# A change to a kernel

A Trainium2 kernel in Tile. Each change is traced through the code before it is run; then its result is given, and at the end why.

## The inputs

From the reference program:

~~~python
D_MODEL = 1024
BATCH = 1
SEQ = 256
DEPTH = 2
N_MIXERS = 4
RMS_EPS = 1e-6
ROPE_THETA = 500000.0
ROPE_FRACTION = 4
A_HEADS = 8
A_HEAD_DIM = D_MODEL // A_HEADS
MOBA_BLOCK = 256
MOBA_TOPK = 3
MOBA_QCHUNK = 16
B_HEADS = 8
B_HEAD_DIM = D_MODEL // (2 * B_HEADS)
B_QBLOCK = 128
SUBLN_EPS = 1e-5
C_WIDTH = D_MODEL
C_BLOCKS = 8
C_BLOCK_DIM = C_WIDTH // C_BLOCKS
C_CONV = 4
LRU_C = 8.0
D_HEADS = 4
D_QK_DIM = D_MODEL // D_HEADS
D_V_DIM = 2 * D_QK_DIM
RET_CHUNK = 128
RET_THETA = 10000.0
GN_EPS = 1e-5
D_FF = 2816
FFN_CONV = 3
kernel_name = "hybrid_moba_diffattn_rglru_retention_trunk"
~~~

The reference program's inputs, by name, type and shape:

~~~text
x: float32 [1, 256, 1024]
norm_mix_g: float32 [2, 1024]
norm_ffn_g: float32 [2, 1024]
norm_final_g: float32 [1024]
a_w_in: float32 [1, 1024, 3072]
a_w_out: float32 [1, 1024, 1024]
b_w_in: float32 [1, 1024, 3072]
b_w_out: float32 [1, 1024, 1024]
b_lam_q1: float32 [1, 64]
b_lam_k1: float32 [1, 64]
b_lam_q2: float32 [1, 64]
b_lam_k2: float32 [1, 64]
b_subln_g: float32 [1, 128]
c_w_in: float32 [0, 1024, 2048]
c_conv_w: float32 [0, 4, 1024]
c_conv_b: float32 [0, 1024]
c_w_a: float32 [0, 8, 128, 128]
c_b_a: float32 [0, 8, 128]
c_w_x: float32 [0, 8, 128, 128]
c_b_x: float32 [0, 8, 128]
c_lambda: float32 [0, 1024]
c_w_out: float32 [0, 1024, 1024]
d_w_in: float32 [0, 1024, 6144]
d_gn_g: float32 [0, 2048]
d_w_out: float32 [0, 2048, 1024]
ffn_w_in: float32 [2, 1024, 5632]
ffn_conv_w: float32 [2, 3, 2816]
ffn_conv_b: float32 [2, 2816]
ffn_w_out: float32 [2, 2816, 1024]
~~~

## The kernel

This version passes the check below.

~~~python
import math
from contextlib import ExitStack
import concourse.bass as bass
import concourse.tile as tile
from concourse import mybir
from concourse._compat import with_exitstack
from concourse.masks import make_identity
F32 = mybir.dt.float32
F32R = mybir.dt.float32r
AF = mybir.ActivationFunctionType
ALU = mybir.AluOpType
PSUM = bass.MemoryType.PSUM
D = 1024
S = 256
NT = S // 128
KT = D // 128
DEPTH = 2
D_FF = 2816
NP = D_FF // 256
RMS_EPS = 1e-6
SUBLN_EPS = 1e-5
LAM_INIT = 0.8 - 0.6 * math.exp(-0.3)
NEG = -1e30
CH = 2048
PER_LAYER = 16 + 3 * NP
ROT = (16, 8)
PRE = 10
@with_exitstack
def tile_trunk(
    ctx: ExitStack,
    tc: tile.TileContext,
    x: bass.AP,
    wts: bass.AP,
    gains: bass.AP,
    conv: bass.AP,
    lams: bass.AP,
    subln: bass.AP,
    rope: bass.AP,
    out: bass.AP,
):
    nc = tc.nc
    const = ctx.enter_context(tc.tile_pool(name="const", bufs=1))
    wpool = ctx.enter_context(tc.tile_pool(name="wpool", bufs=5))
    work = ctx.enter_context(tc.tile_pool(name="work", bufs=2))
    psum = ctx.enter_context(tc.tile_pool(name="psum", bufs=4, space=PSUM))
    ctx.enter_context(tc.manual_schedule())
    def acc():
        return psum.tile([128, 512], F32, name="acc")
    def wk():
        return psum.tile([128, 512], F32, name="wk")
    def arena(shape, dt=F32):
        t = work.tile([128, 1024], F32, name="arena", bufs=10)
        n = 1
        for s in shape:
            n *= s
        t = t[:, :n]
        if dt != F32:
            t = t.bitcast(dt)
        letters = "abcd"[:len(shape)]
        pat = f"p ({' '.join(letters)}) -> p {' '.join(letters)}"
        return t.rearrange(pat, **{c: s for c, s in zip(letters[:-1], shape[:-1])})
    h = [const.tile([128, D], F32, name=f"h{t}") for t in range(NT)]
    for i in range(2):
        nc.sync.dma_start(h[0][:, i * 512:(i + 1) * 512], x[0:128, i * 512:(i + 1) * 512])
    g_tiles = {}
    def load_gain(i):
        row = work.tile([1, D], F32, name="grow", bufs=1)
        nc.sync.dma_start(row, gains[i:i + 1, :])
        g_tiles[i] = work.tile([128, D], F32, name="gain", bufs=2)
        nc.gpsimd.partition_broadcast(g_tiles[i], row)
    cm05 = const.tile([128, 4], F32, name="cm05")
    nc.gpsimd.memset(cm05, -0.5)
    warm = const.tile([128, 4], F32, name="warm")
    nc.scalar.activation(warm, cm05, AF.Exp)
    ident = const.tile([128, 128], F32, name="ident")
    make_identity(nc, ident)
    load_gain(0)
    raws, WH, WL = {}, {}, {}
    n_chunks = DEPTH * PER_LAYER
    state = {"dma": 0, "split": 0}
    def dma_upto(n):
        while state["dma"] <= min(n, n_chunks - 1):
            c = state["dma"]
            r = wpool.tile([128, CH], F32, name="raw", bufs=3)
            if c < 2:
                for i in range(2):
                    nc.sync.dma_start(r[:, i * 1024:(i + 1) * 1024], wts[c, :, i * 1024:(i + 1) * 1024])
                    if c == 0 and i == 0:
                        nc.sync.dma_start(h[1], x[128:256, :])
            else:
                nc.sync.dma_start(r, wts[c])
            raws[c] = r
            state["dma"] += 1
    def split_upto(n):
        while state["split"] < min(n, 2 * n_chunks):
            c, i = divmod(state["split"], 2)
            if i == 0:
                dma_upto(c)
                WH[c] = wpool.tile([128, CH], F32R, name="wh")
                WL[c] = wpool.tile([128, CH], F32R, name="wl")
            s = slice(i * 1024, (i + 1) * 1024)
            r = raws[c][:, s]
            nc.scalar.copy(WH[c][:, s], r)
            nc.vector.tensor_tensor(WL[c][:, s], r, WH[c][:, s].bitcast(F32), op=ALU.subtract)
            state["split"] += 1
            if i == 1:
                raws.pop(c)
                dma_upto(c + 3)
    def pump(c):
        return [(2, lambda: split_upto(2 * c + 1)), (14, lambda: split_upto(2 * c + 2))]
    dma_upto(1)
    mask = const.tile([128, 384], F32, name="mask")
    nc.gpsimd.memset(mask, 0.0)
    for s in (0, 256):
        nc.gpsimd.affine_select(out=mask[:, s:s + 128], in_=mask[:, s:s + 128],
                                compare_op=ALU.is_ge, fill=NEG, base=0,
                                pattern=[[-1, 128]], channel_multiplier=1)
    rope_t = const.tile([128, 192], F32, name="rope")
    nc.sync.dma_start(rope_t, rope)
    conv_t = const.tile([128, DEPTH, 2 * NP, 4], F32, name="conv")
    nc.sync.dma_start(conv_t, conv)
    sub_t = const.tile([128, 1], F32, name="sub")
    nc.sync.dma_start(sub_t, subln)
    lam_t = const.tile([128, 4, 64], F32, name="lamv")
    nc.sync.dma_start(lam_t, bass.AP(tensor=lams.tensor, offset=lams.offset,
                                       ap=[[0, 128], [64, 4], [1, 64]]))
    nlam = const.tile([128, 1], F32, name="nlam")
    gs = const.tile([128, 1], F32, name="gs")
    def lam_setup():
        lp = work.tile([128, 64], F32, name="lp", bufs=1)
        ls = work.tile([128, 2], F32, name="ls", bufs=1)
        for i in range(2):
            nc.vector.tensor_tensor(lp, lam_t[:, 2 * i], lam_t[:, 2 * i + 1], op=ALU.mult)
            nc.vector.reduce_sum(ls[:, i:i + 1], lp, axis=mybir.AxisListType.X)
        le = work.tile([128, 2], F32, name="le", bufs=1)
        nc.scalar.activation(le, ls, AF.Exp)
        nc.vector.scalar_tensor_tensor(nlam, le[:, 1:2], -LAM_INIT, le[:, 0:1],
                                       op0=ALU.add, op1=ALU.subtract)
        nc.vector.tensor_scalar(gs, sub_t, 1.0 - LAM_INIT, None, op0=ALU.mult)
    xh = const.tile([128, NT, KT, 128], F32R, name="xh")
    xl = const.tile([128, NT, KT, 128], F32R, name="xl")
    st = {}
    def stats(t, i):
        if i == 0:
            st[t] = (work.tile([128, D], F32, name="hn"), work.tile([128, 4], F32, name="st"))
        hn, s = st[t]
        c = slice(i * 512, (i + 1) * 512)
        nc.scalar.activation(hn[:, c], h[t][:, c], AF.Square, scale=1.0 / 32.0,
                             accum_out=s[:, i:i + 1])
    def normalise(t, gi):
        hn, s = st[t]
        nc.vector.scalar_tensor_tensor(s[:, 2:3], s[:, 0:1], RMS_EPS, s[:, 1:2],
                                       op0=ALU.add, op1=ALU.add)
        nc.gpsimd.tensor_tensor(s[:, 3:4], s[:, 2:3], cm05[:, 0:1], op=ALU.pow)
        for i in range(2):
            c = slice(i * 512, (i + 1) * 512)
            nc.vector.scalar_tensor_tensor(hn[:, c], h[t][:, c], s[:, 3:4], g_tiles[gi][:, c],
                                           op0=ALU.mult, op1=ALU.mult)
    def norm_t(t, i):
        hn, _ = st[t]
        p = wk()
        for k in range(4):
            nc.tensor.transpose(p[:, k * 128:(k + 1) * 128],
                                hn[:, (4 * i + k) * 128:(4 * i + k + 1) * 128], ident)
        p = p.rearrange("p (k q) -> p k q", k=4)
        ks = slice(4 * i, 4 * i + 4)
        nc.scalar.copy(xh[:, t, ks], p)
        nc.vector.tensor_tensor(xl[:, t, ks], p, xh[:, t, ks].bitcast(F32), op=ALU.subtract)
    def mm(o, l, r, start, stop):
        return lambda: nc.tensor.matmul(o, l, r() if callable(r) else r, start=start, stop=stop)
    def passes(n, lh, ll, rh, rl):
        return ([(k, lh, rh) for k in range(n)] + [(k, lh, rl) for k in range(n)]
                + [(k, ll, rh) for k in range(n)])
    def run(main, smalls=()):
        n = len(main)
        at = {}
        for pos, f in smalls:
            at.setdefault(min(pos, n), []).append(f)
        for i in range(n + 1):
            for f in at.get(i, []):
                f()
            if i < n:
                main[i]()
    def proj(o, c0, t):
        r = []
        for ph in range(3):
            for k in range(KT):
                l = (xh, xh, xl)[ph][:, t, k]
                w = (WH, WL, WH)[ph][c0 + k // 4]
                r.append(mm(o, l, w[:, (k % 4) * 512:(k % 4 + 1) * 512],
                            ph == 0 and k == 0, ph == 2 and k == KT - 1))
        return r
    def proj_part(o, c, k0, t, first, last):
        r = []
        for ph in range(3):
            for k in (k0, k0 + 1):
                l = (xh, xh, xl)[ph][:, t, 4 * (c % 2) + k]
                w = (WH, WL, WH)[ph]
                r.append(mm(o, l, lambda w=w, k=k: w[c][:, k * 512:(k + 1) * 512], first and ph == 0 and k == k0,
                            last and ph == 2 and k == k0 + 1))
        return r
    def mixer(layer, base):
        hd = 128 if layer == 0 else 64
        nh = 512 // hd
        half = ROT[layer]
        scale = hd ** -0.5
        o0 = 0 if layer == 0 else 128
        cc = rope_t[:, o0:o0 + 4 * half].rearrange("p (t i e) -> p t i e", t=2, i=2)
        ss = rope_t[:, o0 + 4 * half:o0 + 8 * half].rearrange("p (t i e) -> p t i e", t=2, i=2)
        fill = {}
        tr = {}
        vs = {}
        pt = {}
        oT = {}
        rot = {}
        def evac_qk(p, kind, hf, t):
            pv = p.rearrange("p (n e) -> p n e", n=nh)
            q = work.tile([128, nh, hd], F32, name="qsb", bufs=3)
            pr = pv[:, :, :2 * half].rearrange("p n (i e) -> p n i e", i=2)
            t1 = work.tile([128, nh, 2, half], F32, name="rp1", bufs=1)
            t2 = work.tile([128, nh, 2, half], F32, name="rp2", bufs=1)
            nc.scalar.copy(q[:, :, 2 * half:], pv[:, :, 2 * half:])
            nc.vector.tensor_tensor(t1, pr, cc[:, t, None].to_broadcast([128, nh, 2, half]), op=ALU.mult)
            for i in range(2):
                nc.vector.tensor_tensor(t2[:, :, i], pr[:, :, 1 - i],
                                        ss[:, t, i, None].to_broadcast([128, nh, half]), op=ALU.mult)
            nc.vector.tensor_tensor(q[:, :, :2 * half].rearrange("p n (i e) -> p n i e", i=2),
                                    t1, t2, op=ALU.add)
            rot[kind, hf, t] = q
        def trans(kind, hf, t):
            q = rot.pop((kind, hf, t)).rearrange("p n e -> p (n e)")
            if t == 0:
                tr[kind, hf] = arena([NT, 4, 128])
            p = wk()
            for k in range(4):
                nc.tensor.transpose(p[:, k * 128:(k + 1) * 128], q[:, k * 128:(k + 1) * 128], ident)
            nc.scalar.copy(tr[kind, hf][:, t], p.rearrange("p (k q) -> p k q", k=4))
        def evac_v(p, hf, t):
            if t == 0:
                vs[hf] = arena([NT, 512])
            nc.scalar.copy(vs[hf][:, t], p)
        maps = 1 if layer == 0 else 2
        probs = {}
        def scores(hh):
            hf, hl = divmod(hh, 4)
            q, k = tr["q", hf], tr["k", hf]
            es = []
            sm = work.tile([128, 4, 2 * maps], F32, name="smx", bufs=3)
            for m in range(maps):
                r = slice(m * hd, (m + 1) * hd) if maps == 2 else slice(0, 128)
                p = wk()
                for b, (tq, tk) in enumerate(((0, 0), (1, 0), (1, 1))):
                    nc.tensor.matmul(p[:, b * 128:(b + 1) * 128], q[r, tq, hl], k[r, tk, hl],
                                     start=True, stop=True)
                s = work.tile([128, 384], F32, name="sc", bufs=4)
                for tq in range(2):
                    c = slice(0, 128) if tq == 0 else slice(128, 384)
                    i = 2 * m + tq
                    nc.vector.tensor_tensor_reduce(s[:, c], p[:, c], mask[:, c], 1.0, NEG,
                                                   op0=ALU.add, op1=ALU.max,
                                                   accum_out=sm[:, 0, i:i + 1])
                es.append(s)
            nc.vector.tensor_scalar(sm[:, 1], sm[:, 0], -scale, None, op0=ALU.mult)
            for m in range(maps):
                for tq in range(2):
                    c = slice(0, 128) if tq == 0 else slice(128, 384)
                    i = 2 * m + tq
                    nc.scalar.activation(es[m][:, c], es[m][:, c], AF.Exp, bias=sm[:, 1, i:i + 1],
                                         scale=scale, accum_out=sm[:, 2, i:i + 1])
            probs[hh] = (es, sm)
        def weigh(hh):
            es, sm = probs[hh]
            nc.vector.reciprocal(sm[:, 3], sm[:, 2])
            if maps == 2:
                nc.vector.tensor_scalar(sm[:, 3, 2:4], sm[:, 3, 2:4], nlam, None, op0=ALU.mult)
            for tq in range(2):
                c = slice(0, 128) if tq == 0 else slice(128, 384)
                if maps == 1:
                    nc.vector.tensor_scalar(es[0][:, c], es[0][:, c], sm[:, 3, tq:tq + 1], None,
                                            op0=ALU.mult)
                else:
                    nc.vector.tensor_scalar(es[1][:, c], es[1][:, c], sm[:, 3, 2 + tq:3 + tq], None,
                                            op0=ALU.mult)
                    nc.vector.scalar_tensor_tensor(es[0][:, c], es[0][:, c], sm[:, 3, tq:tq + 1],
                                                   es[1][:, c], op0=ALU.mult, op1=ALU.add)
        def trans_p(hh):
            es, _ = probs.pop(hh)
            if hh % 2 == 0:
                pt[hh // 2] = arena([2, 384])
            p = wk()
            for b in range(3):
                nc.tensor.transpose(p[:, b * 128:(b + 1) * 128], es[0][:, b * 128:(b + 1) * 128], ident)
            nc.scalar.copy(pt[hh // 2][:, hh % 2], p[:, :384])
        def oT_of(hf):
            if hf not in oT:
                oT[hf] = (arena([NT, 4, 128], F32R), arena([NT, 4, 128], F32R))
            return oT[hf]
        def av_a(pair):
            hf = pair // 2
            v = vs[hf]
            p = wk()
            for j in range(2):
                hl = (2 * pair + j) % 4
                P = pt[pair][:, j]
                vv = [v[:, t, hl * 128:(hl + 1) * 128] for t in range(2)]
                o = p[:, j * 256:(j + 1) * 256]
                nc.tensor.matmul(o[:, 0:128], vv[0], P[:, 0:128], start=True, stop=True)
                nc.tensor.matmul(o[:, 128:256], vv[0], P[:, 128:256], start=True, stop=False)
                nc.tensor.matmul(o[:, 128:256], vv[1], P[:, 256:384], start=False, stop=True)
            oh, ol = oT_of(hf)
            k = (2 * pair) % 4
            pv = p.rearrange("p (j t q) -> p t j q", j=2, t=2)
            nc.scalar.copy(oh[:, :, k:k + 2], pv)
            nc.vector.tensor_tensor(ol[:, :, k:k + 2], pv, oh[:, :, k:k + 2].bitcast(F32),
                                    op=ALU.subtract)
        on = {}
        def av_b(hf, t):
            v = vs[hf]
            p = wk()
            for hl in range(4):
                P = pt[2 * hf + hl // 2][:, hl % 2]
                vv = [v[:, i, hl * 128:(hl + 1) * 128] for i in range(2)]
                o = p[:, hl * 128:(hl + 1) * 128]
                if t == 0:
                    nc.tensor.matmul(o, P[:, 0:128], vv[0], start=True, stop=True)
                else:
                    nc.tensor.matmul(o, P[:, 128:256], vv[0], start=True, stop=False)
                    nc.tensor.matmul(o, P[:, 256:384], vv[1], start=False, stop=True)
            o = work.tile([128, 4, 128], F32, name="qsb", bufs=3)
            s = work.tile([128, 3, 4], F32, name="sub")
            nc.scalar.activation(o.rearrange("p n e -> p (n e)"), p, AF.Square, scale=128 ** -0.5)
            nc.vector.reduce_sum(s[:, 0], o, axis=mybir.AxisListType.X)
            nc.vector.tensor_scalar(s[:, 1], s[:, 0], SUBLN_EPS, None, op0=ALU.add)
            nc.gpsimd.tensor_tensor(s[:, 2], s[:, 1], cm05, op=ALU.pow)
            nc.vector.tensor_tensor(o, p.rearrange("p (n e) -> p n e", n=4),
                                    s[:, 2, :, None].to_broadcast([128, 4, 128]), op=ALU.mult)
            on[hf, t] = o
        def trans_o(hf, t):
            o = on.pop((hf, t))
            oh, ol = oT_of(hf)
            p = wk()
            for k in range(4):
                nc.tensor.transpose(p[:, k * 128:(k + 1) * 128], o[:, k], ident)
            pv = p.rearrange("p (k q) -> p k q", k=4)
            nc.scalar.activation(oh[:, t], pv, AF.Copy, scale=gs)
            nc.vector.scalar_tensor_tensor(ol[:, t], pv, gs, oh[:, t].bitcast(F32),
                                           op0=ALU.mult, op1=ALU.subtract)
        def ev(time, f, *a):
            sl = int(time)
            fill.setdefault(sl, []).append((int((time - sl) * 24), lambda: f(*a)))
        for i, kind in enumerate("qk"):
            for hf in range(2):
                for t in range(2):
                    ev(4 * hf + 2 * i + t + 1.7, trans, kind, hf, t)
        starts = ((5.05, 5.55, 6.05, 6.55, 9.05, 9.5, 10.0, 10.5) if layer == 0 else
                  (5.05, 6.0, 7.0, 8.0, 9.05, 9.7, 10.4, 11.05))
        for hh, s in enumerate(starts):
            ev(s, scores, hh)
            ev(s + 0.46, weigh, hh)
            ev(s + 0.92, trans_p, hh)
        if layer == 0:
            for i, s in enumerate((10.6, 11.0, 12.3, 12.6)):
                ev(s, av_a, i)
        else:
            for t in range(2):
                ev(10.35 + 0.3 * t, av_b, 0, t)
                ev(11.25 + 0.3 * t, trans_o, 0, t)
                ev(12.35 + 0.3 * t, av_b, 1, t)
                ev(13.25 + 0.3 * t, trans_o, 1, t)
        order = [("q", 0), ("k", 0), ("q", 1), ("k", 1), ("v", 0), ("v", 1)]
        slot = 0
        def evac(p, kind, hf, t):
            return lambda: evac_v(p, hf, t) if kind == "v" else evac_qk(p, kind, hf, t)
        if layer == 0:
            ps = [acc(), acc()]
            main = []
            for c in range(2):
                for t in range(2):
                    for k in (0, 2):
                        main += proj_part(ps[t], c, k, t, c == 0 and k == 0, c == 1 and k == 2)
            sm = [(12, lambda: norm_t(1, 0)), (12, lambda: norm_t(1, 1)),
                  (12, lambda: split_upto(4)), (18, lambda: split_upto(5)),
                  (24, lambda: split_upto(6)), (30, lambda: split_upto(7)),
                  (36, evac(ps[0], "q", 0, 0)), (37, lambda: split_upto(8)), (44, lambda: split_upto(9))]
            sm += [(p + 24, f) for p, f in fill.get(1, [])]
            run(main, sm)
            load_gain(1)
            fill.setdefault(2, []).insert(0, (0, evac(ps[1], "q", 0, 1)))
            fill[2].append((12, lam_setup))
        for i, (kind, hf) in enumerate(order):
            for t in range(2):
                if layer or slot > 1:
                    if slot == 0:
                        sm = [(17, lambda: norm_t(1, 0)), (21, lambda: norm_t(1, 1))]
                    else:
                        sm = fill.get(slot, [])
                    p = acc()
                    run(proj(p, base + 2 * i, t), pump(base + 2 * i + 3 + t) + sm)
                    if slot == 0:
                        load_gain(2 * layer + 1)
                    fill.setdefault(slot + 1, []).insert(0, (0, evac(p, kind, hf, t)))
                slot += 1
        b = base + 12
        po = {}
        def part(hf, t, n, lo):
            oh, ol = oT[lo]
            c = b + 2 * lo + n
            r = []
            for ph in range(3):
                for k in range(4):
                    r.append(mm(po[t, n], (oh, oh, ol)[ph][:, t, k],
                                (WH, WL, WH)[ph][c][:, k * 512:(k + 1) * 512],
                                lo == 0 and ph == 0 and k == 0, lo == 1 and ph == 2 and k == 3))
            return r
        for n in range(2):
            for t in range(2):
                po[t, n] = acc()
            run(part(0, 0, n, 0) + part(0, 1, n, 0), fill.get(slot, []) + pump(b + n + 4))
            slot += 1
        split_upto(2 * (b + 6) + 2)
        tail(lambda t: part(1, t, 0, 1), lambda t: part(1, t, 1, 1), po, 2 * layer + 1)
    def tail(m0, m1, po, gi):
        run(m0(0) + m1(0), [(12, lambda: add_h(0, 0, po[0, 0]))])
        add_h(0, 1, po[0, 1])
        normalise(0, gi)
        run(m0(1) + m1(1), [(12, lambda: add_h(1, 0, po[1, 0]))]
            + ([(16, lambda: norm_t(0, 0)), (20, lambda: norm_t(0, 1))] if gi < 2 * DEPTH else []))
        add_h(1, 1, po[1, 1])
        normalise(1, gi)
    def add_h(t, n, p):
        c = slice(n * 512, (n + 1) * 512)
        nc.vector.tensor_tensor(h[t][:, c], p, h[t][:, c], op=ALU.add)
        stats(t, n)
    def ffn(layer, base):
        gi = 2 * layer + 1
        def chunk(j, what):
            return base + 3 * j + (0, 1, 2)[what]
        G = {}
        def first_pair(t):
            p = acc()
            r = []
            for u in range(2):
                for ph in range(3):
                    for k in range(KT):
                        r.append(mm(p[:, u * 256:(u + 1) * 256], (xh, xh, xl)[ph][:, t, k],
                                    (WH, WL, WH)[ph][chunk_of[0, u]][:, k * 256:(k + 1) * 256],
                                    ph == 0 and k == 0, ph == 2 and k == KT - 1))
            return p, r
        def form_b(j, u):
            p = wk()
            c = chunk_of[j, u]
            r = []
            for b in range(2):
                for ph in range(3):
                    for k in range(KT):
                        w = (WH, WL, WH)[ph][c].rearrange("p (k b f) -> p k b f", k=KT, b=2)
                        r.append(mm(p[:, b * 256:(b + 1) * 256], w[:, k, b],
                                    (xh, xh, xl)[ph][:, :, k],
                                    ph == 0 and k == 0, ph == 2 and k == KT - 1))
            return p, r
        def post_gate(j, p):
            y = work.tile([128, 2, 256], F32, name="qsb", bufs=3)
            for b in range(2):
                cw = conv_t[:, layer, 2 * j + b]
                pb = p[:, b * 256:(b + 1) * 256]
                nc.scalar.activation(y[:, b], pb, AF.Identity, bias=cw[:, 3:4], scale=cw[:, 2:3])
                for s in (1, 2):
                    nc.vector.scalar_tensor_tensor(y[:, b, s:], pb[:, :256 - s], cw[:, 2 - s:3 - s],
                                                   y[:, b, s:], op0=ALU.mult, op1=ALU.add)
            nc.scalar.activation(y, y, AF.Silu)
            G[j] = y
        def post_up(j, p):
            y = G[j]
            nc.vector.tensor_tensor(y, y, p.rearrange("p (b q) -> p b q", b=2), op=ALU.mult)
            g = arena([2, 2, 256], F32R)
            nc.scalar.copy(g[:, 0], y)
            nc.vector.tensor_tensor(g[:, 1], y, g[:, 0].bitcast(F32), op=ALU.subtract)
            G[j] = g
        po = {}
        def outp(j, t, n):
            g = G[j]
            c = chunk_of[j, 2]
            r = []
            for ph in range(3):
                for k in range(2):
                    r.append(mm(po[t, n], g[:, (0, 0, 1)[ph], k, t * 128:(t + 1) * 128],
                                (WH, WL, WH)[ph][c][:, k * 1024 + n * 512:k * 1024 + (n + 1) * 512],
                                j == 0 and ph == 0 and k == 0, j == NP - 1 and ph == 2 and k == 1))
            return r
        seq = ffn_order()
        chunk_of = {key: base + i for i, key in enumerate(seq)}
        tok = {}
        tok[0], r = first_pair(0)
        run(r, [(36, lambda: norm_t(1, 0)), (41, lambda: norm_t(1, 1))])
        split_upto(2 * (base + 4) + 2)
        load_gain(gi + 1)
        pg = wk()
        pu = wk()
        def turn(t):
            for u, p in enumerate((pg, pu)):
                for b in range(2):
                    nc.tensor.transpose(p[:, b * 256 + t * 128:b * 256 + (t + 1) * 128],
                                        ts[t][:, u * 256 + b * 128:u * 256 + (b + 1) * 128], ident)
        ts = {}
        def evac_tok(t):
            ts[t] = work.tile([128, 512], F32, name="qsb", bufs=3)
            nc.scalar.copy(ts[t], tok[t])
        evac_tok(0)
        tok[1], r = first_pair(1)
        run(r, [(24, lambda: turn(0))])
        evac_tok(1)
        split_upto(2 * (base + 5) + 2)
        p, r = form_b(1, 0)
        def both():
            turn(1)
            post_gate(0, pg)
            post_up(0, pu)
        run(r, [(16, both)])
        post_gate(1, p)
        split_upto(2 * (base + 6) + 2)
        p, r = form_b(1, 1)
        run(r)
        post_up(1, p)
        for t in range(2):
            for n in range(2):
                po[t, n] = acc()
        for j in range(2, NP):
            for u in range(2):
                split_upto(2 * (chunk_of[j, u] + 3) + 2)
                p, r = form_b(j, u)
                run(r)
                (post_gate if u == 0 else post_up)(j, p)
                if u == 0:
                    split_upto(2 * (chunk_of[j, u] + 4) + 2)
                    r = []
                    for t in range(2):
                        for n in range(2):
                            r += outp(j - 2, t, n)
                    run(r)
        split_upto(2 * (base + len(seq) + 2) + 2)
        tail(lambda t: outp(NP - 2, t, 0) + outp(NP - 1, t, 0),
             lambda t: outp(NP - 2, t, 1) + outp(NP - 1, t, 1), po, gi + 1)
    def finish():
        for t in range(NT):
            for i in range(2):
                c = slice(i * 512, (i + 1) * 512)
                nc.sync.dma_start(out[t * 128:(t + 1) * 128, c], st[t][0][:, c])
    w = wk()
    for i in range(PRE):
        nc.tensor.transpose(w[:, :128], ident, ident)
    stats(0, 0)
    stats(0, 1)
    normalise(0, 0)
    split_upto(1)
    norm_t(0, 0)
    norm_t(0, 1)
    stats(1, 0)
    stats(1, 1)
    normalise(1, 0)
    split_upto(2)
    for layer in range(DEPTH):
        base = layer * PER_LAYER
        mixer(layer, base)
        ffn(layer, base + 16)
    finish()
def ffn_order():
    seq = [(0, 0), (0, 1), (1, 0), (1, 1)]
    for j in range(2, NP):
        seq += [(j, 0), (j - 2, 2), (j, 1)]
    seq += [(NP - 2, 2), (NP - 1, 2)]
    return seq
def kernel(**inputs):
    import numpy as np
    import concourse.bacc as _bacc
    import concourse.tile as _tile
    from concourse.bass_utils import run_bass_kernel_spmd as _run
    a = {n: np.ascontiguousarray(np.asarray(v)) for n, v in inputs.items()}
    f = np.float32
    chunks = []
    def rows(w):
        return w.reshape(-1, 128, w.shape[1]).transpose(1, 0, 2)
    for layer, m in enumerate("ab"):
        w = a[f"{m}_w_in"][0]
        for part, hf in ((0, 0), (1, 0), (0, 1), (1, 1), (2, 0), (2, 1)):
            c = rows(w[:, part * D + hf * 512:part * D + (hf + 1) * 512])
            chunks += [c[:, 0:4], c[:, 4:8]]
        w = a[f"{m}_w_out"][0]
        for k in range(2):
            for n in range(2):
                chunks.append(rows(w[k * 512:(k + 1) * 512, n * 512:(n + 1) * 512]))
        wi, wo = a["ffn_w_in"][layer], a["ffn_w_out"][layer]
        for j, u in ffn_order():
            s = slice(j * 256, (j + 1) * 256)
            if u == 2:
                chunks.append(rows(wo[s]))
            else:
                chunks.append(rows(wi[:, u * D_FF:(u + 1) * D_FF][:, s]))
    wts = np.stack([c.reshape(128, CH) for c in chunks])
    gains = np.stack([a["norm_mix_g"][0], a["norm_ffn_g"][0], a["norm_mix_g"][1], a["norm_ffn_g"][1],
                      a["norm_final_g"]])
    conv = np.concatenate([a["ffn_conv_w"], a["ffn_conv_b"][:, None]], axis=1)
    conv = np.ascontiguousarray(conv.reshape(DEPTH, 4, 2 * NP, 128).transpose(3, 0, 2, 1))
    lams = np.stack([a[f"b_lam_{n}"][0] for n in ("q1", "k1", "q2", "k2")])
    subln = np.ascontiguousarray(a["b_subln_g"][0][:, None])
    tables = []
    for half in ROT:
        inv = f(500000.0) ** (-np.arange(0, 2 * half, 2, dtype=f) / f(2 * half))
        ang = np.arange(S, dtype=f)[:, None] * inv.astype(f)[None, :]
        cos = np.cos(ang.astype(np.float64)).astype(f)
        sin = np.sin(ang.astype(np.float64)).astype(f)
        for pair in ((cos, cos), (-sin, sin)):
            t = np.stack(pair, axis=1).reshape(NT, 128, 2 * half).transpose(1, 0, 2)
            tables.append(t.reshape(128, -1))
    rope = np.ascontiguousarray(np.concatenate(tables, axis=1))
    arrays = {"x": a["x"][0], "wts": wts, "gains": gains, "conv": conv, "lams": lams,
              "subln": subln, "rope": rope}
    nc = _bacc.Bacc("TRN2", target_bir_lowering=False, num_devices=1)
    feed, args = {}, []
    for name, v in arrays.items():
        v = np.ascontiguousarray(v)
        feed[f"in_{name}_dram"] = v
        args.append(nc.dram_tensor(f"in_{name}_dram", v.shape, mybir.dt.from_np(v.dtype),
                                   kind="ExternalInput").ap())
    args.append(nc.dram_tensor("out_0_dram", (S, D), F32, kind="ExternalOutput").ap())
    with _tile.TileContext(nc) as tc:
        tile_trunk(tc, *args)
    r = _run(nc, [feed], core_ids=[0])
    return np.asarray(r.results[0]["out_0_dram"]).reshape(1, S, D)
~~~

## The check

Each version is built for the chip and then run in the instruction-level simulator with its race detector on. The run must end, and the outputs must be finite and agree with the reference within bounds. A version can fail by a data race, a semaphore race, a deadlock, NaN or inf, wrong values, a read of memory that it has not written, or a refusal by the build. The simulator fills memory that was never written with NaN and refuses most reads of bytes that still belong to an earlier tile. Tile gives a tile its slot at its first write; tiles of one tag take their slots in the order in which the code first writes them, while other ready work may be reordered; a deadlock over slots is found when the kernel is built. The race detector takes semaphore waits and drains, with what follows from them, as order. Queue order serves between TensorE's matmuls and transposes, except in the row-tile case below; on another engine it does not order a compute instruction's write after an earlier compute instruction's read, whatever the distance. It also counts as data races, when nothing orders them, two engines on one PSUM bank and 32-partition quadrant, reads included; two matmuls from different row tiles of one tiling mode into one bank and quadrant; and two Pool instructions in which different Q7 cores both read or both write the same 16 partitions, the cores being counted from each operand's start partition. A wait on an engine's compute instruction covers its earlier compute instructions. Most reads of SBUF or PSUM bytes last written under another tensor's name are refused, padding included.

## Change 1, to the kernel above

~~~diff
--- before.py
+++ after.py
@@ -24,7 +24,7 @@
 CH = 2048
 PER_LAYER = 16 + 3 * NP
 ROT = (16, 8)
-PRE = 10
+PRE = 22
 @with_exitstack
 def tile_trunk(
     ctx: ExitStack,
@@ -60,13 +60,14 @@
         pat = f"p ({' '.join(letters)}) -> p {' '.join(letters)}"
         return t.rearrange(pat, **{c: s for c, s in zip(letters[:-1], shape[:-1])})
     h = [const.tile([128, D], F32, name=f"h{t}") for t in range(NT)]
-    for i in range(2):
-        nc.sync.dma_start(h[0][:, i * 512:(i + 1) * 512], x[0:128, i * 512:(i + 1) * 512])
     g_tiles = {}
+    def load_x(t, i):
+        c = slice(i * 512, (i + 1) * 512)
+        nc.sync.dma_start(h[t][:, c], x[t * 128:(t + 1) * 128, c])
     def load_gain(i):
-        row = work.tile([1, D], F32, name="grow", bufs=1)
+        row = work.tile([128, D], F32, name="junk", bufs=1)[0:1]
         nc.sync.dma_start(row, gains[i:i + 1, :])
-        g_tiles[i] = work.tile([128, D], F32, name="gain", bufs=2)
+        g_tiles[i] = work.tile([128, D], F32, name="gain", bufs=1)
         nc.gpsimd.partition_broadcast(g_tiles[i], row)
     cm05 = const.tile([128, 4], F32, name="cm05")
     nc.gpsimd.memset(cm05, -0.5)
@@ -75,6 +76,7 @@
     ident = const.tile([128, 128], F32, name="ident")
     make_identity(nc, ident)
     load_gain(0)
+    load_x(0, 0)
     raws, WH, WL = {}, {}, {}
     n_chunks = DEPTH * PER_LAYER
     state = {"dma": 0, "split": 0}
@@ -82,11 +84,15 @@
         while state["dma"] <= min(n, n_chunks - 1):
             c = state["dma"]
             r = wpool.tile([128, CH], F32, name="raw", bufs=3)
-            if c < 2:
+            if c == 0:
+                for i in range(4):
+                    nc.sync.dma_start(r[:, i * 512:(i + 1) * 512], wts[c, :, i * 512:(i + 1) * 512])
+                    if i == 1:
+                        load_x(1, 0)
+            elif c == 1:
                 for i in range(2):
+                    load_x(i, 1)
                     nc.sync.dma_start(r[:, i * 1024:(i + 1) * 1024], wts[c, :, i * 1024:(i + 1) * 1024])
-                    if c == 0 and i == 0:
-                        nc.sync.dma_start(h[1], x[128:256, :])
             else:
                 nc.sync.dma_start(r, wts[c])
             raws[c] = r
@@ -98,10 +104,12 @@
                 dma_upto(c)
                 WH[c] = wpool.tile([128, CH], F32R, name="wh")
                 WL[c] = wpool.tile([128, CH], F32R, name="wl")
-            s = slice(i * 1024, (i + 1) * 1024)
-            r = raws[c][:, s]
-            nc.scalar.copy(WH[c][:, s], r)
-            nc.vector.tensor_tensor(WL[c][:, s], r, WH[c][:, s].bitcast(F32), op=ALU.subtract)
+            w = 512 if c == 0 else 1024
+            for s in range(i * 1024, (i + 1) * 1024, w):
+                s = slice(s, s + w)
+                r = raws[c][:, s]
+                nc.scalar.copy(WH[c][:, s], r)
+                nc.vector.tensor_tensor(WL[c][:, s], r, WH[c][:, s].bitcast(F32), op=ALU.subtract)
             state["split"] += 1
             if i == 1:
                 raws.pop(c)
@@ -140,22 +148,27 @@
     xh = const.tile([128, NT, KT, 128], F32R, name="xh")
     xl = const.tile([128, NT, KT, 128], F32R, name="xl")
     st = {}
+    def cols(i):
+        return slice(i * 512, (i + 1) * 512)
+    def start_norm(t):
+        st[t] = (work.tile([128, D], F32, name="hn"), work.tile([128, 4], F32, name="st"))
     def stats(t, i):
-        if i == 0:
-            st[t] = (work.tile([128, D], F32, name="hn"), work.tile([128, 4], F32, name="st"))
-        hn, s = st[t]
-        c = slice(i * 512, (i + 1) * 512)
-        nc.scalar.activation(hn[:, c], h[t][:, c], AF.Square, scale=1.0 / 32.0,
-                             accum_out=s[:, i:i + 1])
-    def normalise(t, gi):
-        hn, s = st[t]
+        junk = work.tile([128, D], F32, name="junk", bufs=1)[:, cols(i)]
+        nc.scalar.activation(junk, h[t][:, cols(i)], AF.Square, scale=1.0 / 32.0,
+                             accum_out=st[t][1][:, i:i + 1])
+    def rstd(t):
+        s = st[t][1]
         nc.vector.scalar_tensor_tensor(s[:, 2:3], s[:, 0:1], RMS_EPS, s[:, 1:2],
                                        op0=ALU.add, op1=ALU.add)
         nc.gpsimd.tensor_tensor(s[:, 3:4], s[:, 2:3], cm05[:, 0:1], op=ALU.pow)
+    def times_gain(t, i, gi):
+        nc.vector.tensor_tensor(st[t][0][:, cols(i)], h[t][:, cols(i)], g_tiles[gi][:, cols(i)],
+                                op=ALU.mult)
+    def normalise(t, gi):
+        rstd(t)
         for i in range(2):
-            c = slice(i * 512, (i + 1) * 512)
-            nc.vector.scalar_tensor_tensor(hn[:, c], h[t][:, c], s[:, 3:4], g_tiles[gi][:, c],
-                                           op0=ALU.mult, op1=ALU.mult)
+            nc.vector.scalar_tensor_tensor(st[t][0][:, cols(i)], h[t][:, cols(i)], st[t][1][:, 3:4],
+                                           g_tiles[gi][:, cols(i)], op0=ALU.mult, op1=ALU.mult)
     def norm_t(t, i):
         hn, _ = st[t]
         p = wk()
@@ -205,8 +218,8 @@
         half = ROT[layer]
         scale = hd ** -0.5
         o0 = 0 if layer == 0 else 128
-        cc = rope_t[:, o0:o0 + 4 * half].rearrange("p (t i e) -> p t i e", t=2, i=2)
-        ss = rope_t[:, o0 + 4 * half:o0 + 8 * half].rearrange("p (t i e) -> p t i e", t=2, i=2)
+        cc = rope_t[:, o0:o0 + 4 * half].rearrange("p (t e) -> p t e", t=2)
+        ss = rope_t[:, o0 + 4 * half:o0 + 8 * half].rearrange("p (t e) -> p t e", t=2)
         fill = {}
         tr = {}
         vs = {}
@@ -214,18 +227,21 @@
         oT = {}
         rot = {}
         def evac_qk(p, kind, hf, t):
+            r = st[t][1][:, 3:4]
             pv = p.rearrange("p (n e) -> p n e", n=nh)
             q = work.tile([128, nh, hd], F32, name="qsb", bufs=3)
-            pr = pv[:, :, :2 * half].rearrange("p n (i e) -> p n i e", i=2)
-            t1 = work.tile([128, nh, 2, half], F32, name="rp1", bufs=1)
-            t2 = work.tile([128, nh, 2, half], F32, name="rp2", bufs=1)
-            nc.scalar.copy(q[:, :, 2 * half:], pv[:, :, 2 * half:])
-            nc.vector.tensor_tensor(t1, pr, cc[:, t, None].to_broadcast([128, nh, 2, half]), op=ALU.mult)
+            t1 = work.tile([128, nh, 2 * half], F32, name="rp1", bufs=1)
+            t2 = work.tile([128, nh, 2 * half], F32, name="rp2", bufs=1)
+            nc.vector.scalar_tensor_tensor(t1, pv[:, :, :2 * half], r,
+                                           cc[:, t, None].to_broadcast([128, nh, 2 * half]),
+                                           op0=ALU.mult, op1=ALU.mult)
             for i in range(2):
-                nc.vector.tensor_tensor(t2[:, :, i], pr[:, :, 1 - i],
-                                        ss[:, t, i, None].to_broadcast([128, nh, half]), op=ALU.mult)
-            nc.vector.tensor_tensor(q[:, :, :2 * half].rearrange("p n (i e) -> p n i e", i=2),
-                                    t1, t2, op=ALU.add)
+                a, b = slice(i * half, (i + 1) * half), slice((1 - i) * half, (2 - i) * half)
+                nc.vector.scalar_tensor_tensor(t2[:, :, a], pv[:, :, b], r,
+                                               ss[:, t, None, a].to_broadcast([128, nh, half]),
+                                               op0=ALU.mult, op1=ALU.mult)
+            nc.vector.tensor_tensor(q[:, :, :2 * half], t1, t2, op=ALU.add)
+            nc.scalar.activation(q[:, :, 2 * half:], pv[:, :, 2 * half:], AF.Copy, scale=r)
             rot[kind, hf, t] = q
         def trans(kind, hf, t):
             q = rot.pop((kind, hf, t)).rearrange("p n e -> p (n e)")
@@ -238,7 +254,7 @@
         def evac_v(p, hf, t):
             if t == 0:
                 vs[hf] = arena([NT, 512])
-            nc.scalar.copy(vs[hf][:, t], p)
+            nc.scalar.activation(vs[hf][:, t], p, AF.Copy, scale=st[t][1][:, 3:4])
         maps = 1 if layer == 0 else 2
         probs = {}
         def scores(hh):
@@ -374,15 +390,20 @@
         if layer == 0:
             ps = [acc(), acc()]
             main = []
-            for c in range(2):
-                for t in range(2):
-                    for k in (0, 2):
-                        main += proj_part(ps[t], c, k, t, c == 0 and k == 0, c == 1 and k == 2)
-            sm = [(12, lambda: norm_t(1, 0)), (12, lambda: norm_t(1, 1)),
-                  (12, lambda: split_upto(4)), (18, lambda: split_upto(5)),
-                  (24, lambda: split_upto(6)), (30, lambda: split_upto(7)),
-                  (36, evac(ps[0], "q", 0, 0)), (37, lambda: split_upto(8)), (44, lambda: split_upto(9))]
-            sm += [(p + 24, f) for p, f in fill.get(1, [])]
+            for c, k, t in ((0, 0, 0), (0, 2, 0), (0, 0, 1), (0, 2, 1),
+                            (1, 0, 0), (1, 0, 1), (1, 2, 0), (1, 2, 1)):
+                main += proj_part(ps[t], c, k, t, c == 0 and k == 0, c == 1 and k == 2)
+            sm = [(2, lambda: times_gain(1, 0, 0)), (5, lambda: split_upto(2)),
+                  (11, lambda: norm_t(1, 0)),
+                  (12, lambda: times_gain(0, 1, 0)), (14, lambda: norm_t(0, 1)),
+                  (15, lambda: times_gain(1, 1, 0)), (15, lambda: split_upto(3)),
+                  (24, lambda: norm_t(1, 1)), (25, lambda: split_upto(4))]
+            for t in range(2):
+                sm += [(26, lambda t=t: stats(t, 0)), (26, lambda t=t: stats(t, 1)),
+                       (26, lambda t=t: rstd(t))]
+            sm += [(30, lambda: split_upto(5)), (32, lambda: split_upto(6)), (40, lambda: split_upto(7)),
+                   (42, evac(ps[0], "q", 0, 0)), (43, lambda: split_upto(8)), (47, lambda: split_upto(9))]
+            fill.setdefault(2, []).extend((2, f) for p, f in fill.get(1, []))
             run(main, sm)
             load_gain(1)
             fill.setdefault(2, []).insert(0, (0, evac(ps[1], "q", 0, 1)))
@@ -391,7 +412,7 @@
             for t in range(2):
                 if layer or slot > 1:
                     if slot == 0:
-                        sm = [(17, lambda: norm_t(1, 0)), (21, lambda: norm_t(1, 1))]
+                        sm = [(8, lambda: norm_t(1, 0)), (14, lambda: norm_t(1, 1))]
                     else:
                         sm = fill.get(slot, [])
                     p = acc()
@@ -420,17 +441,27 @@
         split_upto(2 * (b + 6) + 2)
         tail(lambda t: part(1, t, 0, 1), lambda t: part(1, t, 1, 1), po, 2 * layer + 1)
     def tail(m0, m1, po, gi):
-        run(m0(0) + m1(0), [(12, lambda: add_h(0, 0, po[0, 0]))])
-        add_h(0, 1, po[0, 1])
-        normalise(0, gi)
-        run(m0(1) + m1(1), [(12, lambda: add_h(1, 0, po[1, 0]))]
-            + ([(16, lambda: norm_t(0, 0)), (20, lambda: norm_t(0, 1))] if gi < 2 * DEPTH else []))
-        add_h(1, 1, po[1, 1])
-        normalise(1, gi)
-    def add_h(t, n, p):
-        c = slice(n * 512, (n + 1) * 512)
-        nc.vector.tensor_tensor(h[t][:, c], p, h[t][:, c], op=ALU.add)
-        stats(t, n)
+        mix = gi == 2
+        last = gi == 2 * DEPTH
+        def add_h(t, n):
+            if n == 0:
+                start_norm(t)
+            c = cols(n)
+            nc.vector.tensor_tensor(h[t][:, c], po[t, n], h[t][:, c], op=ALU.add)
+            stats(t, n)
+            if mix:
+                times_gain(t, n, gi)
+            if n == 1:
+                rstd(t) if mix else normalise(t, gi)
+        run(m0(0) + m1(0), [(12, lambda: add_h(0, 0))])
+        add_h(0, 1)
+        sm = [(12, lambda: add_h(1, 0))]
+        if mix:
+            sm += [(4, lambda: norm_t(0, 0)), (10, lambda: norm_t(0, 1))]
+        elif not last:
+            sm += [(16, lambda: norm_t(0, 0)), (20, lambda: norm_t(0, 1))]
+        run(m0(1) + m1(1), sm)
+        add_h(1, 1)
     def ffn(layer, base):
         gi = 2 * layer + 1
         def chunk(j, what):
@@ -548,16 +579,11 @@
     w = wk()
     for i in range(PRE):
         nc.tensor.transpose(w[:, :128], ident, ident)
-    stats(0, 0)
-    stats(0, 1)
-    normalise(0, 0)
+    for t in range(2):
+        start_norm(t)
+    times_gain(0, 0, 0)
+    norm_t(0, 0)
     split_upto(1)
-    norm_t(0, 0)
-    norm_t(0, 1)
-    stats(1, 0)
-    stats(1, 1)
-    normalise(1, 0)
-    split_upto(2)
     for layer in range(DEPTH):
         base = layer * PER_LAYER
         mixer(layer, base)
~~~

### Trace

1. Hunks in order.
- `PRE` 10 to 22: more warm-up transposes into one `wk` tile.
- `load_x(t, i)` loads half of `h[t]`. The gain row becomes partition 0 of a [128, 1024] tile tagged "junk" (bufs=1). "gain" drops to bufs=1.
- `load_x(0, 0)` is placed after `load_gain(0)`.
- `dma_upto`: chunk 0 in four DMAs, `load_x(1,0)`, `load_x(0,1)` and `load_x(1,1)` interleaved.
- `split_upto`: chunk 0 is split in 512-column pieces.
- `start_norm`, `stats` (output to a fresh "junk" tile), `rstd`, `times_gain`, `normalise`.
- `cc` and `ss` become [128, 2, 2*half].
- `evac_qk` and `evac_v` scale by `st[t][1][:, 3:4]`.
- Layer 0 opening: new matmul order and new `sm` positions; `fill[1]` moves to `fill[2]`.
- Layer 1 slot 0: `norm_t(1, i)` at positions 8 and 14.
- `tail`: local `add_h`, with `mix` and `last`.
- Prologue shortened.

2. SBUF space per partition. "gain" loses one 4096 B slot. "grow" [1, 1024] took 4096 B on all partitions, and "junk" takes 4096 B. The net is 4 KiB less. `rp1` and `rp2` keep their element counts.

3. Loads. `dma_upto(1)` runs c=0 and c=1, so all four halves of `h` have a DMA before any reader in code. Chunk 0's four DMAs cover columns 0..2047. `split_upto(1)` writes `WH[0]` columns 0:512 and 512:1024, which are k=0,1.

4. Layer 0 opening by hand. There are eight groups of 6 matmuls. A small at position p is emitted before `main[p]`. `proj_part` reads `xh[:, t, 4*(c%2)+k]` and `w[c][:, k*512:]` lazily.
- 0-5 (c0,k0,t0): `xh[:,0,0:2]` comes from the prologue `norm_t(0,0)`; W0 first half from `split_upto(1)`.
- 6-11 (c0,k2,t0): W0 second half from `split_upto(2)` at 5.
- 12-23 (t1, c0): `xh[:,1,0:4]` from `norm_t(1,0)` at 11, after `times_gain(1,0,0)` at 2.
- 24-29 (c1,k0,t0): `norm_t(0,1)` at 14 after `times_gain(0,1,0)` at 12; `split_upto(3)` at 15 creates `WH[1]`.
- 30-35 (c1,k0,t1): `norm_t(1,1)` at 24 after `times_gain(1,1,0)` at 15.
- 36-47: W1 second half from `split_upto(4)` at 25.
- `evac(ps[0])` at 42 follows the stop matmul at 41; `rstd(0)` was emitted at 26.
Each t starts at (c0,k0) and stops at (c1,k2), and `ps[0]`, `ps[1]` are separate banks. Every read has an earlier writer.

5. The moved `fill[1]`. Its only event is `trans("q",0,0)` at time 1.7, now (2, f) in `fill[2]`. `rot["q",0,0]` exists from position 42. `trans("q",0,1)` is at 2.7, position 16 of slot 2, after `evac(ps[1])` at position 0 and after the t=0 call that allocates `tr["q",0]`. "qsb" holds q00 and q01, 2 of 3 slots; q00 is released at position 2.

6. "junk" with one slot: does any wait for the slot point to later code? The order is row(0), four stats tiles at 26, row(1) after `run`, four stats in `tail`, row(2), and so on. A row is released by its `partition_broadcast`, which itself needs the single "gain" slot. A stats tile has only its own ScalarE write. Each stats tile writes one half and nobody reads it, so no unwritten or stale byte is read. The row DMA writes partition 0 and the broadcast reads exactly that.

7. "gain" with one slot. `load_gain(1)` follows all four `times_gain(.,.,0)` (prologue, 2, 12, 15). `load_gain(2)` sits in `ffn(0)` after the mixer's `tail`, whose `normalise(1, 1)` is the last reader of gain 1. `load_gain(3)` sits after layer 1 slot 0, after `add_h(1,1)` of the `mix` tail. `load_gain(4)` follows `normalise(1, 3)`. Each broadcast waits only on readers earlier in code, so no cycle forms. GpSimd's earlier `pow` instructions depend on earlier code as well.

8. "hn" and "st" with two slots. The prologue allocates both pairs; `hn0` is first written before `hn1` and `s0` before `s1`. In the mixer the last readers of `s` are `evac_v` at slots 11 and 12, before `tail` calls `start_norm(0)`. `st[t]` is looked up when the evac lambda runs, still the mixer's pair. In the ffn tail the old `hn1` was last read by `norm_t(1,1)` at position 41 of `first_pair(0)`. The new tiles wait on earlier code only.

9. The `mix` tail (gi=2, `ffn(0)`: gi+1 = 2). `add_h(0,0)` at 12 of 24 matmuls follows `m0(0)`, 12 matmuls ending with the stop for j=NP-1. `add_h(0,1)` writes `hn0` columns 512:1024 and `rstd(0)`. `norm_t(0,0)` at 4 and `norm_t(0,1)` at 10 overwrite `xh[:,0]`; the last `form_b` readers are earlier in code, and `outp` reads `G` only. Layer 1 slot 0 projects t=0, and `norm_t(1,i)` at 8 and 14 read `hn1`, complete after `add_h(1,1)`. For gi=1,3 `normalise` runs, so the ffn sees fully normalised input; for gi=4 `finish` reads normalised `hn`.

10. Values. Projection is linear per token, and the output partition is the token, so (h*g)W times rstd equals the old result. `t1 = p*r*cc`. For i=0, a=0:half and b=half:2*half, so `t2[a] = p[b]*r*(-sin)`; for i=1, `t2[a] = p[0:half]*r*sin`, matching the old `pr[:, :, 1-i]` with `ss[:, t, i]`. The remaining columns and v are scaled by r. Both mixers get unnormalised `xh` and both scale. `rstd` uses `s[:,0:2]`, written by `stats` first.

11. Operand legality. The new `scalar_tensor_tensor` has one PSUM tensor, one SBUF tensor and an SBUF pointer scalar, all starting at partition 0. The Trainium skill, "PSUM — Partial Sum Buffer", allows VectorE one tensor input from PSUM, pointer scalars not counted. Shapes are partition plus two free dims: [128,4,32] and [128,8,16]; the flattening of `cc` removes the fourth dim. `ss[:, t, None, a]` gives [128,1,half], broadcast to [128,nh,half]. `activation` Copy with a pointer scale is a form ScalarE's ACTIVATE takes, as a [128,1] fp32 operand. The builder's own limits on a stride-0 middle dim are not printed.

12. Races. In `evac_qk` the ScalarE read of `pv` now follows the VectorE reads of the same bank; both are one tile, and Tile serialises same-bank pairs of two engines within a tensor. `stats` reads `h` on ScalarE at 26 while VectorE reads it in SBUF; both are reads. The write-after-read on `h` in `add_h` is tracked through the tile. Successive junk tiles in one slot: the new write waits on the old tile's release, which depends on all its accessors, including the Pool read of the row. PSUM "wk" tiles at 11, 14 and 24 each have their readers emitted within `norm_t`, and `w` has only TensorE writes.

13. Weighing. No unwritten read, slot cycle or value change was found. The riskiest new accesses are the single-slot "gain" and "junk" reuse, closed by `load_gain` standing after `normalise(1, gi)` or the last `times_gain`, and the matmul at position 6 reading `WH[0][:, 1024:]`, closed by `(5, lambda: split_upto(2))`. A residual risk is a builder refusal of the broadcast `scalar_tensor_tensor` operands. The version is expected to pass.

Verdict before the run: it passes the check (chance of passing: 77 in 100).

### Result

The version passed the check.

## Why change 1 passed

A near version deadlocked:

~~~text
DeadlockException: Deadlock detected!
Tile wh_197 (needed by I-199, InstTensorCopy from kernel.py::111) is waiting for a slot of tag 'wh' (without tag= or offset=, a tile's tag is its name) of pool 'wpool' (bufs=5); all of that tag's slots are held by wh_151, wh_165, wh_173, wh_181, wh_189.
Tile raw_195 (needed by I-196, InstDMACopy from kernel.py::97) is waiting for a slot of tag 'raw' (without tag= or offset=, a tile's tag is its name) of pool 'wpool' (bufs=2); all of that tag's slots are held by raw_179, raw_187.
If the tiles on a line above must be live at the same time, raise bufs= for their tag or give some of them another tag.
  line 651, in kernel: with _tile.TileContext(nc) as tc:
~~~

From that version to this one:

~~~diff
--- before.py
+++ after.py
@@ -84,5 +84,5 @@
         while state["dma"] <= min(n, n_chunks - 1):
             c = state["dma"]
-            r = wpool.tile([128, CH], F32, name="raw", bufs=2)
+            r = wpool.tile([128, CH], F32, name="raw", bufs=3)
             if c == 0:
                 for i in range(4):
@@ -105,7 +105,7 @@
                 WH[c] = wpool.tile([128, CH], F32R, name="wh")
                 WL[c] = wpool.tile([128, CH], F32R, name="wl")
-            n = 512 if c == 0 else 1024
-            for s in range(i * 1024, (i + 1) * 1024, n):
-                s = slice(s, s + n)
+            w = 512 if c == 0 else 1024
+            for s in range(i * 1024, (i + 1) * 1024, w):
+                s = slice(s, s + w)
                 r = raws[c][:, s]
                 nc.scalar.copy(WH[c][:, s], r)
~~~

The fragile place is the new loop in `split_upto`. It stops on `state["split"] < min(n, 2 * n_chunks)`, and the change adds a piece width inside it. `w = 512 if c == 0 else 1024` leaves the argument `n` alone. So `WH[5]` is first written at position 2 of slot 2, after the last matmul on chunk 0 (position 23 of the opening).

The near version wrote `n = 512 if c == 0 else 1024`. The bound became min(512, 196) = 196, so the prologue's `split_upto(1)` split every chunk before any projection matmul.

The numbering fits: wh_151 to wh_165 is 14 (chunk 0's four pieces, two raw loads), then steps of 8 with no matmul between. So wh_151 to wh_189 are likely chunks 0 to 4, and wh_197 is chunk 5.

The rule comes from the message: a sixth `wh` tile waits for one of five slots. Chunk 0's matmuls for t=1 need the ScalarE copy in `norm_t(1, 0)`, emitted after I-199, which likely closes the cycle.

The wait of raw_195 is a consequence: raw_179 is likely chunk 5's source, held until I-199 runs. A smaller `raw` pool alone: not run. The build found the deadlock, so no program existed.

The trace in hindsight. The forecast was right. Step 4 decided it, matching each opening matmul to an earlier writer; steps 6 and 7 closed the single-slot cycles. One clause of step 9 is false as written: `outp` reads `WH` and `WL` as well as `G`; what the step needed, that `outp` does not read `xh` or `xl`, holds. The risk that the near version shows stayed unexamined: step 3 took `split_upto(1)` to stop after one half without checking that `w` leaves `n` intact, and no step counted `wh` slots (`split_upto(9)` at 47 makes the fifth tile, `WH[4]`). Step 11 rested on unprinted builder limits for the broadcast operand; the build accepted it. Step 12 rested on Tile's ordering of the PSUM bank and "junk" slot; the race detector raised nothing, which settles nothing about the chip.

To carry over. When a change adds a local variable inside a pacing loop such as `split_upto`, check that it does not rebind the loop's bound. Then count the live tiles of each tag against `bufs` at each call, and confirm that the oldest tile's readers are emitted before the write that needs its slot.
